# A change to a kernel

A Trainium2 kernel in raw Bass. Each change is traced through the code before it is run; then its result is given, and at the end why.

## The inputs

From the reference program:

~~~python
D_MODEL = 1024
BATCH = 1
SEQ = 256
DEPTH = 2
CHUNK = 64
N_MIXERS = 2
N_CONV_LAYERS = (DEPTH + 1) // 2
N_MLA_LAYERS = DEPTH // 2
CONV_WIDTH = 31
MLA_HEADS = 8
MLA_NOPE = 128
MLA_ROPE = 64
MLA_V = 128
MLA_Q_RANK = 384
MLA_KV_RANK = 256
ROPE_THETA = 10000.0
Q_BLOCK = 128
PEER_HEADS = 8
PEER_N_KEYS = 128
PEER_N_EXPERTS = PEER_N_KEYS * PEER_N_KEYS
PEER_D_QUERY = 256
PEER_TOPK = 16
PEER_TOKEN_BLOCK = 128
LN_EPS = 1e-5
RMS_EPS = 1e-6
DEEPNORM_ALPHA = (2 * DEPTH) ** 0.25
DEEPNORM_BETA = (8 * DEPTH) ** -0.25
kernel_name = 'hybrid_conv_mla_peer_deepnorm'
_drawn_inputs = setup_inputs
def setup_inputs(seed: int = 0) -> dict:
    key = jax.random.key(seed)
    ks = jax.random.split(key, 32)
    f32 = jnp.float32
    D, L, Lc, Lm = D_MODEL, DEPTH, N_CONV_LAYERS, N_MLA_LAYERS
    nrm = lambda k, shape, s: jax.random.normal(k, shape, f32) * s
    gain = lambda k, shape: 1.0 + 0.02 * jax.random.normal(k, shape, f32)
    x = jax.random.normal(ks[0], (BATCH, SEQ, D), f32)
    offsets = jax.random.randint(ks[1], (BATCH, 1), 0, 4096, dtype=jnp.int32)
    positions = offsets + jnp.arange(SEQ, dtype=jnp.int32)[None, :]
    return {
        'x': x,
        'positions': positions,
        'conv_w_in': nrm(ks[2], (Lc, D, 2 * D), D ** -0.5),
        'conv_b_in': nrm(ks[3], (Lc, 2 * D), 0.02),
        'conv_w_dw': nrm(ks[4], (Lc, CONV_WIDTH, D), CONV_WIDTH ** -0.5),
        'conv_b_dw': nrm(ks[5], (Lc, D), 0.02),
        'conv_ln_g': gain(ks[6], (Lc, D)),
        'conv_ln_b': nrm(ks[7], (Lc, D), 0.02),
        'conv_w_out': nrm(ks[8], (Lc, D, D), D ** -0.5 * DEEPNORM_BETA),
        'conv_b_out': nrm(ks[9], (Lc, D), 0.02),
        'mla_w_in': nrm(ks[10], (Lm, D, MLA_Q_RANK + MLA_KV_RANK + MLA_ROPE), D ** -0.5),
        'mla_q_norm': gain(ks[11], (Lm, MLA_Q_RANK)),
        'mla_kv_norm': gain(ks[12], (Lm, MLA_KV_RANK)),
        'mla_w_uq': nrm(ks[13], (Lm, MLA_Q_RANK, MLA_HEADS * (MLA_NOPE + MLA_ROPE)), MLA_Q_RANK ** -0.5),
        'mla_w_uk': nrm(ks[14], (Lm, MLA_KV_RANK, MLA_HEADS * MLA_NOPE), MLA_KV_RANK ** -0.5),
        'mla_w_uv': nrm(ks[15], (Lm, MLA_KV_RANK, MLA_HEADS * MLA_V), MLA_KV_RANK ** -0.5 * DEEPNORM_BETA),
        'mla_w_out': nrm(ks[16], (Lm, MLA_HEADS * MLA_V, D), (MLA_HEADS * MLA_V) ** -0.5 * DEEPNORM_BETA),
        'peer_w_q': nrm(ks[17], (L, D, PEER_HEADS * PEER_D_QUERY), D ** -0.5),
        'peer_sub_keys': nrm(ks[18], (L, 2, PEER_N_KEYS, PEER_D_QUERY // 2), (PEER_D_QUERY // 2) ** -0.5),
        'peer_u': nrm(ks[19], (L, PEER_N_EXPERTS, D), D ** -0.5),
        'peer_v': nrm(ks[20], (L, PEER_N_EXPERTS, D), DEEPNORM_BETA),
        'ln1_g': gain(ks[21], (L, D)),
        'ln1_b': nrm(ks[22], (L, D), 0.02),
        'ln2_g': gain(ks[23], (L, D)),
        'ln2_b': nrm(ks[24], (L, D), 0.02),
    }
def setup_inputs(seed=0):
    import zlib
    import numpy as np
    out = dict(_drawn_inputs(seed))
    spreads = {}
    factors = {'mla_q_norm': 8.0, 'mla_kv_norm': 8.0}
    for name, (base, spread) in spreads.items():
        noise = np.random.default_rng([zlib.crc32(name.encode()), seed]).standard_normal(out[name].shape)
        drawn = base * np.exp(spread * noise) if base else spread * noise
        out[name] = __import__('jax').numpy.asarray(drawn.astype(out[name].dtype))
    for name, factor in factors.items():
        out[name] = (out[name] * factor).astype(out[name].dtype)
    return out
~~~

## The kernel

This version passes the check below. Parts that the changes do not touch are left out, as marked.

~~~python
from contextlib import ExitStack
import concourse.bass as bass
from concourse import mybir
F32 = mybir.dt.float32
F32R = mybir.dt.float32r
F16 = mybir.dt.float16
I32 = mybir.dt.int32
U32 = mybir.dt.uint32
ACT = mybir.ActivationFunctionType
ALU = mybir.AluOpType
AX = mybir.AxisListType
P = 128
D = 1024
T = 256
HALVES = T // P
KD = D // P
DEPTH = 2
ALPHA = float((2 * DEPTH) ** 0.25)
LN_EPS = 1e-5
RMS_EPS = 1e-6
TAPS = 31
# ... lines 22 to 31 stand in the diff
KQ, KKV = Q_RANK // P, KV_RANK // P
CHUNK = 64
SCALE = float((NOPE + ROPE) ** -0.5)
MASKED = -1e30
PH = 8
NKEYS = 128
# ... lines 38 to 40 left out
RING = 3
BANKS = 4
EARLY = 40
# ... lines 44 to 47 left out
BATCH = 8
BATCHES = T // BATCH
# ... lines 50 to 56 stand in the diff
TRIG_AT = 56
WEIGHTS_AT = (94, 98, 102, 106, 110, 114)
STREAM = [("conv_in", 2 * KD), ("conv_out", KD), ("wq0", HP), ("u0", NKEYS), ("v0", NKEYS),
          ("mla_in", KQ + KKV + 1), ("mla_out", KD), ("wq1", HP), ("u1", NKEYS), ("v1", NKEYS)]
FIRST, BLOCKS = {}, {}
_g = 0
for _name, _n in STREAM:
    FIRST[_name], BLOCKS[_name] = _g, _n
# ... lines 65 to 77 stand in the diff
MLA_COLS = KQ + KKV + 1
LN_ROWS = [3, 2, 2, 2]
TAIL = 8
TURN_AFTER = 2
# ... lines 82 to 85 left out
for _n, _room in enumerate((91, 99, 107, 44, 52)):
    far("conv_out", RING + _n, _room)
for _n, _room in enumerate((64, 75, 83, 0)):
# ... lines 89 to 94 left out
            far(f"v{_layer}", _i, V_FAR[_k])
for _n, _room in enumerate((74, 82, 90, 12, 100)):
# ... lines 97 to 102 stand in the diff
    _home = ("far", FAR[_c]) if _c in FAR else _c % RING
    if _home in _last and (_c not in FAR or _last[_home] >= _c - 2 * (len(V_FAR) + RING)):
        USED_BEFORE[_c] = _last[_home] + 1
    _last[_home] = _c
def last_high(c):
    n = c - FIRST["v0"] if c < FIRST["mla_in"] else c - FIRST["v1"]
    return c + RING + max(0, n - GROW_FROM + 1) // GROW_EVERY
def bank_of(n):
# ... lines 111 to 117 stand in the diff
            return ctx.enter_context(nc.sbuf_tensor(name, shape, dtype))
        def sem(name):
            return ctx.enter_context(nc.semaphore(name))
# ... lines 121 to 123 left out
        raw = sb("raw", [P, RING, D])
        high = sb("high", [P, RING, D], F32R)
        low = sb("low", [P, RING, D], F32R)
        xT_high = sb("xT_high", [P, KD, T], F32R)
        xT_low = sb("xT_low", [P, KD, T], F32R)
        x = sb("x", [P, HALVES, D])
        aux = sb("aux", [P, 3 * D])
        iota = sb("iota", [P, P])
        ident = sb("ident", [P, P])
        ones = sb("ones", [P, P])
        index2 = sb("index2", [P, BATCHES, 2, BATCH, 2], F16)
        gate2 = sb("gate2", [P, BATCHES, 2, BATCH, 2], F16)
        iota16 = sb("iota16", [P, P], F16)
# ... lines 137 to 139 left out
        work = ctx.enter_context(nc.psum_tensor("work", [P, 4, 512], F32))
        y = ctx.enter_context(nc.psum_tensor("y", [P, 4, 512], F32))
        def room(slot, width, dtype=None):
            flat = big[:].rearrange("p b t -> p (b t)")[:, slot * T:slot * T + width]
# ... lines 144 to 158 stand in the diff
        top_v = room(80, HALVES * HP * TOPK)
# ... lines 160 to 200 left out
        uv_w = room(100, KKV * D).rearrange("p (k n) -> p k n", n=D)
        k_masked = room(108, 2 * T).rearrange("p (q t) -> p q t", q=2)
        landed = [sem(f"block_landed_{s}") for s in range(RING)]
        high_made = sem("high_made")
# ... lines 205 to 211 stand in the diff
        ln_in = [sem(f"ln_rows_in_{n}") for n in range(2 * DEPTH)]
# ... lines 213 to 215 left out
        consts = sem("constants_made")
# ... lines 217 to 222 left out
        xT_hi_ok = sem("xT_high_made")
        xT_lo_ok = sem("xT_low_made")
        y_half = sem("first_half_combined")
        var_ok = sem("variance_made")
        std_ok = sem("std_made")
# ... lines 228 to 245 stand in the diff
        expo_in = sem("gates_centred")
# ... lines 247 to 287 left out
        def high_at(c):
            if c in FAR:
                return far_homes[:, FAR[c]:FAR[c] + 4, :].rearrange("p b t -> p (b t)")
            return high[:, c % RING, :]
        def low_at(c):
# ... lines 293 to 298 stand in the diff
        def spread_gates(b):
# ... lines 300 to 305 left out
        def _(sp):
            def load(name, c):
                slot = c % RING
                src = blocks[name[:-1] if name[-1] in "01" else name]
# ... lines 310 to 320 stand in the diff
            for name, _ in STREAM:
                for c in range(max(FIRST[name], RING), end_of[name]):
                    sp.wait_ge(high_made, c - RING + 1)
                    sp.wait_ge(low_made[c % RING], c // RING)
                    load(name, c)
            sp.wait_ge(x_ready[0], 2 * DEPTH)
            sp.dma_start(out[0], x[:, 0, :]).then_inc(out_ok, 16)
            for part in range(PARTS):
                cols = slice(part * D // PARTS, (part + 1) * D // PARTS)
                sp.wait_ge(x_ready[1], PARTS * (2 * DEPTH - 1) + part + 1)
                sp.dma_start(out[1][:, cols], x[:, 1, cols]).then_inc(out_ok, 16)
            sp.wait_ge(out_ok, 16 * (1 + PARTS))
        def make_low(eng, ops, c):
            slot = c % RING
            eng.wait_ge(high_made, c + 1)
            ops.tensor_tensor(low_at(c), raw[:, slot, :], high_at(c).bitcast(F32),
                              ALU.subtract).then_inc(low_made[slot], 1)
        @block.gpsimd
        def _(pool):
            def low_stage(a, b):
                for c in range(a, b):
                    make_low(pool, nc.gpsimd, c)
            nc.gpsimd.iota(iota[:], [[1, P]], base=0, channel_multiplier=0,
                           allow_small_or_imprecise_dtypes=True).then_inc(consts, 1)
            nc.gpsimd.memset(ident[:], 0.0).then_inc(pool_fill, 1)
            nc.gpsimd.memset(rms_eps, RMS_EPS)
            nc.gpsimd.memset(ones[:], 1.0).then_inc(consts, 1)
            nc.gpsimd.memset(padded[:, :, 0:PAD], 0.0).then_inc(consts, 1)
# ... lines 349 to 355 stand in the diff
                if w >= 4:
                    pool.wait_ge(pool_step, w - 3)
                nc.gpsimd.tensor_tensor(total, products[:, w - 2, :] if w < 4 else total, product,
                                        ALU.add).then_inc(pool_step, 1)
# ... lines 360 to 365 stand in the diff
                low_stage(u0 + PICK_LOWS[1], u0 + EARLY + 4)
                if layer == 0:
                    pool.wait_ge(block_used, end_of["mla_in"])
                    nc.gpsimd.memset(mask, 0.0).then_inc(pool_fill, 1)
                    nc.gpsimd.memset(k_masked, 0.0).then_inc(consts, 1)
                    pool.wait_ge(pool_fill, 2)
                    nc.gpsimd.memset(mask[0:CHUNK, CHUNK:P], MASKED).then_inc(consts, 1)
                    nc.gpsimd.memset(mask[0:CHUNK, 3 * P - CHUNK:3 * P], MASKED).then_inc(consts, 1)
                    low_stage(FIRST["mla_out"] + RING, FIRST["wq1"] + LEAD["wq1"])
        @block.tensor
        def _(pe):
            def wait_low(c):
# ... lines 378 to 388 stand in the diff
                    if c >= full + RING:
# ... lines 390 to 397 stand in the diff
                                              start=(k == 0 and n == 0),
# ... lines 399 to 402 left out
            def project(name, lo=0, hi=None, splits=None):
                first = FIRST[name]
# ... lines 405 to 425 left out
            def turn_rows(dst, src, n):
                for j in range(n):
                    cols = slice(j * P, (j + 1) * P)
                    mm = nc.tensor.transpose(dst[:, cols], src[:, cols], ident[:])
                return mm
            def combine_block(a_slot, c, start, stop, halves=range(HALVES), sides=range(2)):
# ... lines 432 to 438 left out
                                                  start=(start and n == 0), stop=(stop and n == 2))
# ... lines 440 to 461 stand in the diff
                        pe.wait_ge(x_ready[0], n + 1)
                    elif h == 1 and k % PART == 0:
                        pe.wait_ge(x_ready[1], PARTS * n + k // PART + 1)
                    mm = nc.tensor.transpose(work[:, 2 * h + k // 4, (k % 4) * P:(k % 4 + 1) * P],
                                             x[:, h, k * P:(k + 1) * P], ident[:])
                    if k % PART == PART - 1:
                        mm.then_inc(x_turned, 1)
            def wait_xT(n):
                pe.wait_ge(xT_hi_ok, n)
# ... lines 471 to 505 stand in the diff
                    lead("mla_in", 1, 0, latents, LEAD_COLS, y[:, 0, :]).then_inc(lead_mm, 1)
# ... lines 507 to 510 left out
                    turn_rows(work[:, 0, :], lat_rows[:, 0, 0:LEAD_COLS], 4).then_inc(lat_turned, 1)
                    lead("mla_in", 1, 1, keys_, KV_RANK, y[:, 3, 0:KV_RANK])
                    pe.wait_ge(q_rows_ok, 2)
                    turn_rows(work[:, 1, :], lat_rows[:, 1, 0:LEAD_COLS], 4).then_inc(lat_turned, 1)
# ... lines 515 to 664 left out
        def _(act):
            A = nc.scalar.activation
            def load_table(function, n):
                A(warm[:, n:n + 1], ones[:, 0:1], function)
            rounded = [0]
            def make_high(c):
                assert c == rounded[0]
                rounded[0] += 1
                slot = c % RING
                act.wait_ge(landed[slot], 16 * (c // RING + 1))
                if c in USED_BEFORE:
                    act.wait_ge(block_used, USED_BEFORE[c])
                A(high_at(c), raw[:, slot, :], ACT.Copy).then_inc(high_made, 1)
            def highs_to(c):
                for n in range(rounded[0], c + 1):
                    make_high(n)
# ... lines 681 to 686 left out
            def ln_rows(n, rows=None):
                for r in rows or range(LN_ROWS[n]):
                    act.dma_start(aux[:, r * D:(r + 1) * D],
                                  ln_par[n, r:r + 1, :].to_broadcast([P, D])).then_inc(ln_in[n], 16)
            def std(n, h):
# ... lines 692 to 694 left out
                A(stats[:, 30 + h:31 + h], stats[:, 28 + h:29 + h], ACT.Sqrt).then_inc(std_ok, 1)
            def split_xT(n, h):
                for part in range(PARTS):
                    act.wait_ge(x_turned, PARTS * (HALVES * n + h) + part + 1)
                    A(xT_high[:, PART * part:PART * (part + 1), h * P:(h + 1) * P],
                      work[:, 2 * h + part, :].rearrange("p (k t) -> p k t", t=P),
                      ACT.Copy).then_inc(xT_hi_ok, 1)
            def norm_and_split(n, ready):
                std(n, 0)
                split_xT(n, 0)
# ... lines 705 to 776 stand in the diff
                    g0 = FIRST["mla_in"]
                    def rms(part, h, rank):
                        n = HALVES * part + h
                        A(lat_sq[:, 0:rank], y[:, 2 * h + part, 0:rank], ACT.Square,
# ... lines 781 to 784 left out
                        A(rms_root[:, n:n + 1], rms_sum[:, n:n + 1], ACT.Sqrt, bias=rms_eps,
                          scale=1.0 / rank).then_inc(rms_std, 1)
                        if part == 0:
                            act.wait_ge(rms_ok, h + 1)
                            A(lat_rows[:, h, 0:Q_RANK], y[:, 2 * h, 0:Q_RANK], ACT.Identity,
                              scale=rms_inv[:, n:n + 1]).then_inc(q_rows_ok, 1)
# ... lines 791 to 934 left out
        def _(dve):
            V = nc.vector
            count = [0]
            def step(ins):
                count[0] += 1
                ins.then_inc(v_step, 1)
                dve.wait_ge(v_step, count[0])
            def step_before(ins):
                count[0] += 1
                ins.then_inc(v_step, 1)
                if count[0] > 1:
                    dve.wait_ge(v_step, count[0] - 1)
            def low_stage(a, b):
                for c in range(a, b):
                    make_low(dve, V, c)
# ... lines 950 to 1169 left out
            def angles(stage):
# ... lines 1171 to 1185 left out
                else:
                    spare = turns_hi
                    step(V.tensor_scalar(angle, angle, 3.1415925, -3.1415925, ALU.min, ALU.max))
                    step(V.tensor_scalar(spare, angle, -1.0, None, ALU.mult))
# ... lines 1190 to 1258 stand in the diff
                        n = HALVES * part + h
                        dve.wait_ge(rms_std, n + 1)
                        return V.reciprocal(rms_inv[:, n:n + 1], rms_root[:, n:n + 1])
                    def key_rows(h):
                        step(invert(1, h))
                        V.tensor_scalar(lat_rows[:, h, LEAD_COLS:], y[:, 2 * h + 1, 0:KV_RANK],
                                        rms_inv[:, 2 + h:3 + h], None, ALU.mult).then_inc(kv_rows_ok, 1)
# ... lines 1266 to 1328 left out
                    def out_low(h):
                        dve.wait_ge(att_h, h + 1)
                        V.tensor_tensor(xT_low[:, h, :], work[:, 3, 0:T],
                                        xT_high[:, h, :].bitcast(F32), ALU.subtract).then_inc(att_l, 1)
# ... lines 1333 to 1342 left out
                            out_low(h - 1)
# ... lines 1344 to 1352 stand in the diff
                low_stage(FIRST[f"wq{layer}"] + LEAD[f"wq{layer}"], end_of[f"wq{layer}"] + RING)
# ... lines 1354 to 1367 left out
    for _ in range(2):
        scale = 2.0 ** (10 - math.floor(math.log2(rest)))
# ... lines 1370 to 1373 left out
def kernel(x, positions, conv_w_in, conv_b_in, conv_w_dw, conv_b_dw, conv_ln_g, conv_ln_b,
# ... lines 1375 to 1380 left out
    arr = {k: np.asarray(v) for k, v in dict(
        x=x, positions=positions, conv_w_in=conv_w_in, conv_b_in=conv_b_in, conv_w_dw=conv_w_dw,
        conv_b_dw=conv_b_dw, conv_ln_g=conv_ln_g, conv_ln_b=conv_ln_b, conv_w_out=conv_w_out,
        conv_b_out=conv_b_out, mla_w_in=mla_w_in, mla_q_norm=mla_q_norm, mla_kv_norm=mla_kv_norm,
        mla_w_uq=mla_w_uq, mla_w_uk=mla_w_uk, mla_w_uv=mla_w_uv, mla_w_out=mla_w_out,
        peer_w_q=peer_w_q, peer_sub_keys=peer_sub_keys, peer_u=peer_u, peer_v=peer_v,
# ... lines 1387 to 1398 left out
    xr = arr["x"][0]
    w_in = arr["conv_w_in"][0]
    conv_in = stationary(w_in).reshape(2, KD, P, D).transpose(1, 0, 2, 3).reshape(2 * KD, P, D)
    conv_par = np.concatenate(
# ... lines 1403 to 1408 stand in the diff
    mla_in = np.concatenate([moving(np.concatenate(
        [w[:, :Q_RANK], np.tile(w[:, r0:r0 + half], 2), np.tile(w[:, r0 + half:r0 + ROPE], 2)], axis=1)),
        moving(w[:, Q_RANK:r0])])
    uq = arr["mla_w_uq"][0].reshape(Q_RANK, HEADS, NOPE + ROPE)
# ... lines 1413 to 1415 left out
    w_uq = uq.reshape(12, KQ, P, P).transpose(2, 0, 1, 3)
    w_uk = arr["mla_w_uk"][0].reshape(KKV, P, HEADS, P).transpose(1, 2, 0, 3)
    w_uv = arr["mla_w_uv"][0].reshape(KKV, P, D).transpose(1, 0, 2)
    freq = (1.0 / (np.float32(10000.0) ** (np.arange(0, ROPE, 2, dtype=np.float32)
                                           / np.float32(ROPE)))).astype(np.float32)
    mla_par = np.concatenate([per_channel(arr["mla_q_norm"][0]), per_channel(arr["mla_kv_norm"][0]),
                              np.tile(freq, 4)[:, None]], axis=1)
    ln_par = np.stack([np.stack([arr["ln1_g"][0], arr["ln1_b"][0], arr["conv_b_out"][0]]),
# ... lines 1424 to 1427 left out
    ins = {
        "x_rows": xr.reshape(HALVES, P, D),
# ... lines 1430 to 1435 stand in the diff
        "w_uq": w_uq, "w_uk": w_uk, "w_uv": w_uv,
        "conv_in": conv_in,
        "conv_out": arr["conv_w_out"][0].reshape(KD, P, D),
# ... lines 1439 to 1445 left out
    ins = {k: np.ascontiguousarray(v) for k, v in ins.items()}
# ... lines 1447 to 1455 left out
~~~

## The check

Each version is built for the chip and then run in the instruction-level simulator with its race detector on. The run must end, and the outputs must be finite and agree with the reference within bounds. A version can fail by a data race, a semaphore race, a deadlock, NaN or inf, wrong values, a read of memory that it has not written, or a refusal by the build. The simulator fills memory that was never written with NaN and refuses most reads of bytes that still belong to an earlier tile.

## Change 1, to the kernel above

~~~diff
--- before.py
+++ after.py
@@ -22,10 +22,15 @@
 PAD = TAPS - 1
 ROW = PAD + T + 2
 PE_CHUNKS = (5, 6)
-DVE_CHUNKS = ((0, 1), (2, 3, 4))
 POOL_CHUNK = 7
+DIAG_LOADS = 4
+LANES = ((0, 1), (2, 3))
+SHARED, SHARED_TAPS = 4, 22
+AHEAD = 12
+GLU_AT = {28: 2, 42: 3, 56: 4, 70: 5, 84: 6, 98: 7}
 PRODUCTS = 6
-GLU_AT = {3: 5, 6: 6, 11: 7}
+GROUPS = 4
+PER_GROUP = KD // GROUPS
 HEADS = 8
 NOPE, ROPE = 128, 64
 Q_RANK, KV_RANK = 384, 256
@@ -50,7 +55,6 @@
 PER_BATCH = 2
 GATE_SCALE = 2.0 ** 15
 assert EARLY + PER_BATCH * BATCHES <= NKEYS
-DIAGONALS = 2
 OUT_HIGHS = (0, 1, 2, 3, 4, 5, 7, 8)
 OUT_LAG, OUT_WHOLE, OUT_TURN = 2, 2, 3
 ANGLES_AT = (16, 24, 32, 40)
@@ -65,13 +69,15 @@
     _g += _n
 LEAD = {"wq0": 4, "mla_in": KQ + KKV + 1, "wq1": 4}
 LEAD_COLS = 512
-PROJECTED = {"conv_in": 0, "wq0": 2 * KD}
+PROJECTED = {"wq0": KD}
 PROJECTED["u0"] = PROJECTED["wq0"] + HP - LEAD["wq0"]
 PROJECTED["wq1"] = PROJECTED["u0"] + NKEYS
 PROJECTED["u1"] = PROJECTED["wq1"] + HP - LEAD["wq1"]
 PARTS = 2
 PART = KD // PARTS
-SPLITS_BEFORE = [PARTS + KD + HALVES * PARTS * _n for _n in range(2 * DEPTH - 1)]
+X_PARTS = 4
+X_PART = KD // X_PARTS
+SPLITS_BEFORE = [X_PARTS + HALVES * GROUPS + HALVES * PARTS * _n for _n in range(2 * DEPTH - 1)]
 C_BIN, C_BDW, C_LNG, C_LNB, C_TAPS = 0, 2 * KD, 3 * KD, 4 * KD, 5 * KD
 CONV_COLS = 5 * KD + KD * TAPS
 M_FREQ = KQ + KKV
@@ -97,6 +103,7 @@
     far("mla_out", RING + _n, _room)
 for _n, _room in enumerate((112, 120, 0, 20)):
     far("wq1", _n, _room)
+OUT_LOWS_POOL = [FIRST["conv_out"] + _n for _n in (2, 3, 5, 6)] + [FIRST["wq0"] + _n for _n in (1, 3)]
 USED_BEFORE = {}
 _last = {}
 for _c in range(_g):
@@ -111,7 +118,7 @@
     return (n + RING) % BANKS
 def gated_tokens(n):
     return min(T, BATCH * ((n - EARLY) // PER_BATCH + 1))
-def program(nc, x_rows, x_cols, positions, conv_par, mla_par, ln_par, keys, w_uq, w_uk, w_uv,
+def program(nc, x_rows, x_cols, positions, conv_par, diag, mla_par, ln_par, keys, w_uq, w_uk, w_uv,
             blocks, out):
     with ExitStack() as ctx:
         def sb(name, shape, dtype=F32):
@@ -144,15 +151,14 @@
             return flat if dtype is None else flat.bitcast(dtype)
         xT_in = room(0, KD * T).rearrange("p (k t) -> p k t", k=KD)
         conv_p = room(8, CONV_COLS)
-        value = room(44, KD * T).rearrange("p (k t) -> p k t", k=KD)
         value_gate = room(52, KD * T).rearrange("p (k t) -> p k t", k=KD)
         padded = room(14, KD * ROW).rearrange("p (k t) -> p k t", k=KD)
         conv = room(24, KD * T).rearrange("p (k t) -> p k t", k=KD)
-        squares = room(32, KD * T).rearrange("p (k t) -> p k t", k=KD)
-        diagonals = room(60, len(PE_CHUNKS) * TAPS * P).rearrange("p (c w n) -> p c w n", w=TAPS, n=P)
+        rows_n = room(32, HALVES * D).rearrange("p (h n) -> p h n", h=HALVES)
+        row_stats = room(10, 64)
+        diagonals = room(60, len(PE_CHUNKS) * TAPS * P).rearrange("p (c m) -> p c m", m=TAPS * P)
         products = room(0, PRODUCTS * T).rearrange("p (s t) -> p s t", t=T)
         pool_sums = room(40, 2 * T).rearrange("p (s t) -> p s t", s=2)
-        mean_c, var_c, std_c, rstd_c = (room(40 + n, T) for n in range(4))
         keysT = room(73, 2 * NKEYS).rearrange("p (s n) -> p s n", s=2)
         queryT = room(112, HP * T).rearrange("p (j t) -> p j t", j=HP)
         scores = room(96, HALVES * HP * NKEYS).rearrange("p (j n) -> p j n", n=NKEYS)
@@ -205,7 +211,11 @@
         low_made = [sem(f"low_made_{s}") for s in range(RING)]
         block_used = sem("block_used")
         emptied = sem("emptied")
-        xT_in_ok = [sem(f"xT_input_in_{part}") for part in range(PARTS)]
+        xT_in_ok = [sem(f"xT_input_in_{part}") for part in range(X_PARTS)]
+        first_landed = sem("first_half_block_landed")
+        first_high = sem("first_half_block_high")
+        first_low = sem("first_half_block_low")
+        diag_in = [sem(f"diagonals_in_{c}") for c in range(len(PE_CHUNKS))]
         conv_par_in = sem("conv_parameters_in")
         keys_in = sem("keys_in")
         x_in = sem("x_in")
@@ -228,18 +238,17 @@
         v_step = sem("vector_step")
         glu_ok = sem("glu_made")
         conv_done = sem("conv_done")
-        diag_ok = sem("diagonals_made")
         product_ok = sem("tap_products_made")
         pool_step = sem("pool_step")
         pool_conv = sem("conv_on_pool")
         pe_conv = sem("conv_on_tensor_engine")
         pe_conv_ok = sem("conv_on_tensor_engine_copied")
-        stat_mm = sem("column_sums_made")
-        mean_ok = sem("centred")
-        sq_ok = sem("squares_made")
+        rows_mm = sem("conv_rows_transposed")
+        rows_seen = sem("conv_rows_measured")
         cvar_ok = sem("conv_variance_made")
         cstd_ok = sem("conv_std_made")
         norm_ok = sem("conv_normalised")
+        cols_mm = sem("conv_columns_transposed")
         silu_ok = sem("silu_made")
         score_mm = sem("scores_made")
         score_ok = sem("scores_copied")
@@ -293,6 +302,12 @@
             if c in FAR:
                 return far_homes[:, FAR[c] + 4:FAR[c] + 8, :].rearrange("p b t -> p (b t)")
             return low[:, c % RING, :]
+        def group_bank(h, g):
+            bank = ((work[:, 0, :], y[:, 2, :], work[:, 1, :], y[:, 3, :]),
+                    (work[:, 2, :], work[:, 0, :], work[:, 3, :], work[:, 1, :]))[h][g]
+            return bank[:, 0:PER_GROUP * P].rearrange("p (k t) -> p k t", t=P)
+        def row_bank(h, k):
+            return work[:, 2 * h + k // PART, k % PART * P:(k % PART + 1) * P]
         def tap(k, w):
             at = C_TAPS + k * TAPS + w
             return conv_p[:, at:at + 1]
@@ -310,11 +325,13 @@
                 if name[-1] in "01":
                     src = src[int(name[-1])]
                 sp.dma_start(raw[:, slot, :], src[c - FIRST[name]]).then_inc(landed[slot], 16)
-            for part in range(PARTS):
-                ks = slice(PART * part, PART * (part + 1))
+            for part in range(X_PARTS):
+                ks = slice(X_PART * part, X_PART * (part + 1))
                 sp.dma_start(xT_in[:, ks, :], x_cols[:, ks, :]).then_inc(xT_in_ok[part], 16)
-                if part == 0:
-                    load("conv_in", 0)
+                if part < 2:
+                    cols = slice(part * D // 2, (part + 1) * D // 2)
+                    sp.dma_start(raw[:, 0, cols], blocks["conv_in"][0][:, cols]).then_inc(
+                        (first_landed, landed[0])[part], 16)
             sp.dma_start(conv_p, conv_par).then_inc(conv_par_in, 16)
             for g in range(1, RING):
                 load("conv_in", g)
@@ -349,7 +366,14 @@
             pool.wait_ge(pool_fill, 1)
             nc.gpsimd.affine_select(out=ident[:], in_=ident[:], compare_op=ALU.not_equal, fill=1.0,
                                     base=0, pattern=[[-1, P]], channel_multiplier=1).then_inc(consts, 1)
-            low_stage(0, FIRST["conv_out"] + 2 * RING)
+            left, right = slice(0, D // 2), slice(D // 2, D)
+            pool.wait_ge(first_high, 1)
+            nc.gpsimd.tensor_tensor(low[:, 0, left], raw[:, 0, left], high[:, 0, left].bitcast(F32),
+                                    ALU.subtract).then_inc(first_low, 1)
+            pool.wait_ge(high_made, 1)
+            nc.gpsimd.tensor_tensor(low[:, 0, right], raw[:, 0, right], high[:, 0, right].bitcast(F32),
+                                    ALU.subtract).then_inc(low_made[0], 1)
+            low_stage(1, FIRST["conv_out"] + 1)
             for w in range(2, TAPS):
                 pool.wait_ge(product_ok, w + 1)
                 total, product = pool_sums[:, w % 2, :], products[:, w % PRODUCTS, :]
@@ -360,6 +384,8 @@
             pool.wait_ge(pool_step, TAPS - 2)
             nc.gpsimd.tensor_tensor(conv[:, POOL_CHUNK, :], pool_sums[:, 0, :], pool_sums[:, 1, :],
                                     ALU.add).then_inc(pool_conv, 1)
+            for c in OUT_LOWS_POOL:
+                make_low(pool, nc.gpsimd, c)
             for layer in range(DEPTH):
                 u0 = FIRST[f"u{layer}"]
                 low_stage(u0 + RING, u0 + PICK_LOWS[0])
@@ -378,11 +404,17 @@
                 pe.wait_ge(low_made[c % RING], c // RING + 1)
             def project_block(name, c, splits=None, release=False):
                 first = FIRST[name]
-                wait_low(c)
+                if c > 0:
+                    wait_low(c)
                 if name[0] == "u":
                     out_ = work[:, bank_of(c - first), 0:T]
                     if c >= first + BANKS:
                         pe.wait_ge(emptied, c - BANKS + 1 - first + PROJECTED[name])
+                elif name == "conv_in":
+                    out_ = work[:, c % BANKS, 0:T]
+                    if c >= BANKS:
+                        chunk, gate = divmod(c - BANKS, 2)
+                        pe.wait_ge(emptied if gate else glu_ok, chunk + 1)
                 else:
                     out_ = work[:, c % RING, 0:T]
                     full = first + LEAD.get(name, 0)
@@ -390,8 +422,12 @@
                         pe.wait_ge(emptied, c - RING + 1 - full + PROJECTED[name])
                 w_high, w_low = high_at(c), low_at(c)
                 for k in range(KD):
-                    if splits is not None and k % PART == 0:
-                        wait_xT(splits + k // PART)
+                    if splits is not None and k % X_PART == 0:
+                        wait_xT(splits + k // X_PART)
+                        if k == 0:
+                            pe.wait_ge(first_low, 1)
+                        elif k == PART:
+                            wait_low(c)
                     cols = slice(k * P, (k + 1) * P)
                     for n, (w, m) in enumerate(((w_high, xT_high), (w_high, xT_low), (w_low, xT_high))):
                         mm = nc.tensor.matmul(out_, w[:, cols], m[:, k, :],
@@ -440,22 +476,24 @@
                 if HALVES - 1 in halves and 1 in sides:
                     mm.then_inc(block_used, 1)
                 return mm
-            def combine_second_half(part, norm, blocks, turn_after):
+            def combine_second_half(part, norm, blocks, turn_after, wait_block=None):
                 for n in blocks:
+                    if wait_block is not None:
+                        wait_block(n)
                     mm = part(n, (1,), (0,))
                 mm.then_inc(y_left, 1)
                 for i, n in enumerate(blocks):
                     if i == turn_after and norm < 2 * DEPTH - 1:
                         turn_half(norm, 0)
                     part(n, (1,), (1,))
-            def combine_tail(first, norm, wait_block, whole):
+            def combine_tail(first, norm, wait_block, whole, wait_half=None):
                 def part(n, halves, sides=range(2)):
                     return combine_block(n, first + n, whole and n == 0, n == TAIL - 1, halves, sides)
                 for n in range(TAIL):
                     wait_block(first + n)
                     mm = part(n, (0,))
                 mm.then_inc(y_half, 1)
-                combine_second_half(part, norm, range(TAIL), TURN_AFTER)
+                combine_second_half(part, norm, range(TAIL), TURN_AFTER, wait_half)
             def turn_half(n, h):
                 for k in range(KD):
                     if h == 0 and k == 0:
@@ -471,35 +509,50 @@
                 pe.wait_ge(xT_lo_ok, n)
             project("conv_in", splits=1)
             pe.wait_ge(consts, 4)
-            def chunk_sum(col, src, k, n):
-                return nc.tensor.matmul(work[:, 3, col:col + T], ones[:], src[:, k, :],
-                                        start=(n == 0), stop=(n == KD - 1))
+            def to_rows(k):
+                for h in range(HALVES):
+                    mm = nc.tensor.transpose(row_bank(h, k), conv[:, k, h * P:(h + 1) * P], ident[:])
+                return mm
+            def to_columns(h, part):
+                pe.wait_ge(norm_ok, PARTS * h + part + 1)
+                for k in range(PART * part, PART * (part + 1)):
+                    g, n = divmod(k, PER_GROUP)
+                    mm = nc.tensor.transpose(group_bank(h, g)[:, n, :], rows_n[:, h, k * P:(k + 1) * P], ident[:])
+                    if n == PER_GROUP - 1:
+                        mm.then_inc(cols_mm, 1)
             for c, k in enumerate(PE_CHUNKS):
                 pe.wait_ge(glu_ok, k + 1)
+                pe.wait_ge(diag_in[c], 16 * DIAG_LOADS)
                 for w in range(TAPS):
-                    pe.wait_ge(diag_ok, c * TAPS + w + 1)
-                    mm = nc.tensor.matmul(y[:, c, 0:T], diagonals[:, c, w, :], padded[:, k, w:w + T],
-                                          start=(w == 0), stop=(w == TAPS - 1))
+                    mm = nc.tensor.matmul(y[:, c, 0:T], diagonals[:, c, w * P:(w + 1) * P],
+                                          padded[:, k, w:w + T], start=(w == 0), stop=(w == TAPS - 1))
                 mm.then_inc(pe_conv, 1)
-            by_vector = [k for chunks in DVE_CHUNKS for k in chunks]
-            order = by_vector[:2] + list(PE_CHUNKS) + by_vector[2:] + [POOL_CHUNK]
-            for n, k in enumerate(order):
-                if k == POOL_CHUNK:
-                    pe.wait_ge(pool_conv, 1)
-                elif k in PE_CHUNKS:
-                    pe.wait_ge(pe_conv_ok, PE_CHUNKS.index(k) + 1)
-                else:
-                    pe.wait_ge(conv_done, by_vector.index(k) + 1)
-                mm = chunk_sum(0, conv, k, n)
-            mm.then_inc(stat_mm, 1)
-            for k in range(KD):
-                pe.wait_ge(sq_ok, k + 1)
-                mm = chunk_sum(T, squares, k, k)
-            mm.then_inc(stat_mm, 1)
+            pe.wait_ge(emptied, KD)
+            pe.wait_ge(glu_ok, KD)
+            pe.wait_ge(conv_done, SHARED + 1)
+            for k in range(SHARED + 1):
+                to_rows(k)
+            pe.wait_ge(pe_conv_ok, 1)
+            to_rows(PE_CHUNKS[0]).then_inc(rows_mm, 1)
+            pe.wait_ge(rows_seen, 1)
+            pe.wait_ge(pool_conv, 1)
+            to_rows(POOL_CHUNK)
+            pe.wait_ge(pe_conv_ok, 2)
+            to_rows(PE_CHUNKS[1]).then_inc(rows_mm, 1)
             def wait_conv(c):
+                n = c - FIRST["conv_out"]
                 wait_low(c)
-                wait_xT(PARTS + c - FIRST["conv_out"] + 1)
-            combine_tail(FIRST["conv_out"], 0, wait_conv, True)
+                if n % PER_GROUP == 0:
+                    wait_xT(X_PARTS + n // PER_GROUP + 1)
+                if n == 2:
+                    to_columns(0, 1)
+                elif n in (4, 5):
+                    to_columns(1, n - 4)
+            def wait_conv_half(n):
+                if n % PER_GROUP == 0:
+                    wait_xT(X_PARTS + GROUPS + n // PER_GROUP + 1)
+            to_columns(0, 0)
+            combine_tail(FIRST["conv_out"], 0, wait_conv, True, wait_conv_half)
             for layer in range(DEPTH):
                 if layer == 1:
                     latents, keys_ = range(0, 4), range(4, LEAD["mla_in"])
@@ -705,72 +758,78 @@
                 highs_to(ready)
                 std(n, 1)
                 split_xT(n, 1)
-            act.wait_ge(xT_in_ok[0], 16)
-            for part in range(PARTS):
-                if part > 0:
-                    make_high(0)
-                    act.wait_ge(xT_in_ok[part], 16)
-                ks = slice(PART * part, PART * (part + 1))
+            def round_x(part):
+                ks = slice(X_PART * part, X_PART * (part + 1))
+                act.wait_ge(xT_in_ok[part], 16)
                 A(xT_high[:, ks, :], xT_in[:, ks, :], ACT.Copy).then_inc(xT_hi_ok, 1)
-            for g in range(1, RING):
-                make_high(g)
+            left, right = slice(0, D // 2), slice(D // 2, D)
+            round_x(0)
+            act.wait_ge(first_landed, 16)
+            A(high[:, 0, left], raw[:, 0, left], ACT.Copy).then_inc(first_high, 1)
+            round_x(1)
+            act.wait_ge(landed[0], 16)
+            A(high[:, 0, right], raw[:, 0, right], ACT.Copy).then_inc(high_made, 1)
+            rounded[0] = 1
+            for part in range(2, X_PARTS):
+                round_x(part)
+            highs_to(RING - 1)
             act.wait_ge(conv_par_in, 16)
             act.wait_ge(consts, 4)
-            def diagonal(n):
-                c, w = n // TAPS, n % TAPS
-                at = C_TAPS + PE_CHUNKS[c] * TAPS + w
-                A(diagonals[:, c, w, :], ident[:], ACT.Identity,
-                  scale=conv_p[:, at:at + 1]).then_inc(diag_ok, 1)
+            def load_diagonals(n):
+                c, part = divmod(n, DIAG_LOADS)
+                edges = [(part + i) * TAPS // DIAG_LOADS * P for i in range(2)]
+                act.dma_start(diagonals[:, c, edges[0]:edges[1]],
+                              diag[:, c, edges[0]:edges[1]]).then_inc(diag_in[c], 16)
             for t in range(2 * KD):
-                if t - RING in range(HALVES):
-                    h = t - RING
+                chunk, gate = divmod(t, 2)
+                if t == RING or t == RING + 2:
+                    h = (t - RING) // 2
                     act.dma_start(x[:, h, :], x_rows[h]).then_inc(x_in, 16)
-                elif t - RING - HALVES in range(LN_ROWS[0]):
-                    ln_rows(0, [t - RING - HALVES])
+                elif t in (13, 14, 15):
+                    ln_rows(0, [t - 13])
+                elif 4 <= t < 13 and t != RING + 2:
+                    load_diagonals(t - 4 - (t > RING + 2))
                 act.wait_ge(block_used, t + 1)
-                chunk, gate = t // 2, t % 2
-                bias = conv_p[:, C_BIN + gate * KD + chunk:C_BIN + gate * KD + chunk + 1]
-                dst = value_gate if gate else value
-                A(dst[:, chunk, :], work[:, t % RING, 0:T], ACT.Sigmoid if gate else ACT.Identity,
-                  bias=bias).then_inc(emptied, 1)
+                if gate:
+                    bias = conv_p[:, C_BIN + KD + chunk:C_BIN + KD + chunk + 1]
+                    A(value_gate[:, chunk, :], work[:, t % BANKS, 0:T], ACT.Sigmoid,
+                      bias=bias).then_inc(emptied, 1)
                 make_high(t + RING)
-                for n in range(DIAGONALS * t, DIAGONALS * (t + 1)):
-                    diagonal(n)
-            highs_to(FIRST["conv_out"] + 2 * RING - 1)
             act.wait_ge(glu_ok, POOL_CHUNK + 1)
             for w in range(TAPS):
-                if w in (8, 16):
+                if w == 8:
                     make_high(rounded[0])
                 if w >= PRODUCTS:
                     act.wait_ge(pool_step, 1 if w == PRODUCTS else max(2, w - PRODUCTS - 1))
                 bias = conv_p[:, C_BDW + POOL_CHUNK:C_BDW + POOL_CHUNK + 1] if w == 0 else 0.0
                 A(products[:, w % PRODUCTS, :], padded[:, POOL_CHUNK, w:w + T], ACT.Identity,
                   bias=bias, scale=tap(POOL_CHUNK, w)).then_inc(product_ok, 1)
-                n = DIAGONALS * 2 * KD + w
-                if n < len(PE_CHUNKS) * TAPS:
-                    diagonal(n)
+            load_table(ACT.Sqrt, 0)
             for c, k in enumerate(PE_CHUNKS):
                 act.wait_ge(pe_conv, c + 1)
                 A(conv[:, k, :], y[:, c, 0:T], ACT.Identity,
                   bias=conv_p[:, C_BDW + k:C_BDW + k + 1]).then_inc(pe_conv_ok, 1)
             act.dma_start(keysT, keys[0]).then_inc(keys_in, 16)
-            for k in range(KD):
-                act.wait_ge(mean_ok, k + 1)
-                A(squares[:, k, :], conv[:, k, :], ACT.Square).then_inc(sq_ok, 1)
-            load_table(ACT.Sqrt, 0)
             act.wait_ge(cvar_ok, 1)
-            A(std_c, var_c, ACT.Sqrt).then_inc(cstd_ok, 1)
+            A(row_stats[:, 54:56], row_stats[:, 52:54], ACT.Sqrt).then_inc(cstd_ok, 1)
             load_table(ACT.Silu, 1)
-            for k in range(KD + 1):
-                if k < KD:
-                    act.wait_ge(norm_ok, k + 1)
-                    A(squares[:, k, :], conv[:, k, :], ACT.Silu,
-                      bias=conv_p[:, C_LNB + k:C_LNB + k + 1],
-                      scale=conv_p[:, C_LNG + k:C_LNG + k + 1]).then_inc(silu_ok, 1)
-                if k > 0:
-                    act.wait_ge(silu_ok, k)
-                    A(xT_high[:, k - 1, :], squares[:, k - 1, :], ACT.Copy).then_inc(xT_hi_ok, 1)
-            act.wait_ge(pool_conv, 1)
+            def silu(h, g):
+                act.wait_ge(cols_mm, GROUPS * h + g + 1)
+                for k in range(PER_GROUP * g, PER_GROUP * (g + 1)):
+                    chunk = group_bank(h, g)[:, k % PER_GROUP, :]
+                    ins = A(chunk, chunk, ACT.Silu,
+                            bias=conv_p[:, C_LNB + k:C_LNB + k + 1],
+                            scale=conv_p[:, C_LNG + k:C_LNG + k + 1])
+                ins.then_inc(silu_ok, 1)
+                act.wait_ge(silu_ok, GROUPS * h + g + 1)
+                ks = slice(PER_GROUP * g, PER_GROUP * (g + 1))
+                A(xT_high[:, ks, h * P:(h + 1) * P], group_bank(h, g), ACT.Copy).then_inc(xT_hi_ok, 1)
+            for g in range(GROUPS):
+                silu(0, g)
+            make_high(rounded[0])
+            make_high(rounded[0])
+            for g in range(GROUPS):
+                silu(1, g)
             highs_to(FIRST["wq0"] + LEAD["wq0"] - 1)
             for layer in range(DEPTH):
                 if layer == 1:
@@ -1190,69 +1249,109 @@
                     step(V.tensor_tensor(spare, spare, angle, ALU.max))
                     V.tensor_scalar(turns, spare, -1.0, 1.5707963267948966, ALU.mult,
                                     ALU.add).then_inc(ang_ok, 1)
-            for part in range(PARTS):
-                ks = slice(PART * part, PART * (part + 1))
+            dve.wait_ge(consts, 4)
+            V.tensor_copy(iota16[:], iota[:])
+            for part in range(X_PARTS):
+                ks = slice(X_PART * part, X_PART * (part + 1))
                 dve.wait_ge(xT_hi_ok, part + 1)
                 V.tensor_tensor(xT_low[:, ks, :], xT_in[:, ks, :], xT_high[:, ks, :].bitcast(F32),
                                 ALU.subtract).then_inc(xT_lo_ok, 1)
-            dve.wait_ge(consts, 4)
-            V.tensor_copy(iota16[:], iota[:])
             dve.wait_ge(conv_par_in, 16)
             def glu(k):
-                dve.wait_ge(emptied, 2 * k + 2)
-                V.tensor_tensor(padded[:, k, PAD:PAD + T], value[:, k, :], value_gate[:, k, :],
-                                ALU.mult).then_inc(glu_ok, 1)
-            for g, chunks in enumerate(DVE_CHUNKS):
-                for k in chunks:
-                    glu(k)
-                sums = [y[:, 2 + (n // 2 + g) % 2, n % 2 * T:(n % 2 + 1) * T] for n in range(len(chunks))]
-                for w in range(TAPS):
-                    if g == 1 and w in GLU_AT:
-                        glu(GLU_AT[w])
-                    for k, total in zip(chunks, sums):
-                        if w == 0:
-                            dve.wait_ge(glu_ok, k + 1)
-                            ins = V.tensor_scalar(total, padded[:, k, 0:T], tap(k, 0),
-                                                  conv_p[:, C_BDW + k:C_BDW + k + 1],
-                                                  ALU.mult, ALU.add)
-                        else:
-                            ins = V.scalar_tensor_tensor(conv[:, k, :] if w == TAPS - 1 else total,
-                                                         padded[:, k, w:w + T], tap(k, w), total,
-                                                         ALU.mult, ALU.add)
-                        if w < TAPS - 1:
-                            step_before(ins)
-                        else:
-                            ins.then_inc(conv_done, 1)
-                    if w == TAPS - 2:
+                dve.wait_ge(emptied, k + 1)
+                V.scalar_tensor_tensor(padded[:, k, PAD:PAD + T], work[:, 2 * k % BANKS, 0:T],
+                                       conv_p[:, C_BIN + k:C_BIN + k + 1], value_gate[:, k, :],
+                                       ALU.add, ALU.mult).then_inc(glu_ok, 1)
+            def tap_sum(k, w, total, start, dst):
+                if start:
+                    dve.wait_ge(glu_ok, k + 1)
+                    bias = conv_p[:, C_BDW + k:C_BDW + k + 1] if w == 0 else None
+                    return V.tensor_scalar(dst, padded[:, k, w:w + T], tap(k, w), bias, ALU.mult,
+                                           ALU.add if w == 0 else ALU.bypass)
+                return V.scalar_tensor_tensor(dst, padded[:, k, w:w + T], tap(k, w), total,
+                                              ALU.mult, ALU.add)
+            def total_of(lane, n):
+                return y[:, 2 + lane, n % 2 * T:(n % 2 + 1) * T]
+            def chunk_of(lane, i):
+                n, w = divmod(i, TAPS)
+                if n < len(LANES):
+                    return LANES[n][lane], w, n
+                return SHARED, w + (0, SHARED_TAPS)[lane], n
+            lengths = (2 * TAPS + SHARED_TAPS, 2 * TAPS + TAPS - SHARED_TAPS)
+            done = [0, 0]
+            def next_tap(lane):
+                if sum(done) in GLU_AT:
+                    glu(GLU_AT[sum(done)])
+                k, w, n = chunk_of(lane, done[lane])
+                start = done[lane] % TAPS == 0
+                total = total_of(lane, n)
+                done[lane] += 1
+                if w == TAPS - 1 and k != SHARED:
+                    dve.wait_ge(v_step, count[0])
+                    tap_sum(k, w, total, start, conv[:, k, :]).then_inc(conv_done, 1)
+                else:
+                    step_before(tap_sum(k, w, total, start, conv[:, k, :] if w == TAPS - 1 else total))
+            glu(0)
+            for _ in range(AHEAD):
+                next_tap(0)
+                dve.wait_ge(v_step, count[0])
+            glu(1)
+            while done[0] < lengths[0] or done[1] < lengths[1]:
+                for lane in (1, 0):
+                    if done[lane] < lengths[lane]:
+                        next_tap(lane)
+                    else:
                         dve.wait_ge(v_step, count[0])
-            dve.wait_ge(pe_conv_ok, len(PE_CHUNKS))
-            dve.wait_ge(pool_conv, 1)
-            make_low(dve, V, FIRST["conv_out"] + 2 * RING)
-            dve.wait_ge(stat_mm, 1)
-            step(V.tensor_scalar(mean_c, work[:, 3, 0:T], 1.0 / D, None, ALU.mult))
-            for k in range(KD):
-                V.tensor_tensor(conv[:, k, :], conv[:, k, :], mean_c, ALU.subtract).then_inc(mean_ok, 1)
-            make_low(dve, V, FIRST["conv_out"] + 2 * RING + 1)
-            dve.wait_ge(stat_mm, 2)
-            V.tensor_scalar(var_c, work[:, 3, T:2 * T], 1.0 / D, LN_EPS, ALU.mult,
+            dve.wait_ge(v_step, count[0])
+            V.tensor_tensor(conv[:, SHARED, :], conv[:, SHARED, :], total_of(0, 2),
+                            ALU.add).then_inc(conv_done, 1)
+            def measure_rows(h, g):
+                bank = work[:, 2 * h + PER_GROUP * g // PART, :]
+                at, col = PER_GROUP * g % PART * P, 24 * h + 6 * g
+                return V.bn_stats(row_stats[:, col:col + 6], bank[:, at:at + PER_GROUP * P])
+            dve.wait_ge(x_in, 16 * HALVES)
+            dve.wait_ge(ln_in[0], 16 * LN_ROWS[0])
+            dve.wait_ge(rows_mm, 1)
+            for g in range(GROUPS - 1):
+                for h in range(HALVES):
+                    last = measure_rows(h, g)
+            last.then_inc(rows_seen, 1)
+            make_low(dve, V, FIRST["conv_out"] + 1)
+            dve.wait_ge(rows_mm, 2)
+            for h in range(HALVES):
+                last = measure_rows(h, GROUPS - 1)
+            step(last)
+            for h in range(HALVES):
+                last = V.bn_aggr(row_stats[:, 48 + 2 * h:50 + 2 * h], row_stats[:, 24 * h:24 * h + 24])
+            step(last)
+            V.tensor_scalar(row_stats[:, 52:54], row_stats[:, 49:52:2], LN_EPS, None,
                             ALU.add).then_inc(cvar_ok, 1)
             dve.wait_ge(cstd_ok, 1)
-            step(V.reciprocal(rstd_c, std_c))
-            for k in range(KD + 2):
-                if k < KD:
-                    V.tensor_tensor(conv[:, k, :], conv[:, k, :], rstd_c, ALU.mult).then_inc(norm_ok, 1)
-                if k >= 2:
-                    dve.wait_ge(xT_hi_ok, PARTS + k - 1)
-                    V.tensor_tensor(xT_low[:, k - 2, :], squares[:, k - 2, :],
-                                    xT_high[:, k - 2, :].bitcast(F32),
-                                    ALU.subtract).then_inc(xT_lo_ok, 1)
-            dve.wait_ge(x_in, 16 * HALVES)
-            dve.wait_ge(ln_in[0], 16 * LN_ROWS[0])
+            step(V.reciprocal(row_stats[:, 56:58], row_stats[:, 54:56]))
+            for h in range(HALVES):
+                for part in range(PARTS):
+                    cols = slice(part * D // PARTS, (part + 1) * D // PARTS)
+                    V.tensor_scalar(rows_n[:, h, cols], work[:, 2 * h + part, :],
+                                    row_stats[:, 48 + 2 * h:49 + 2 * h], row_stats[:, 56 + h:57 + h],
+                                    ALU.subtract, ALU.mult).then_inc(norm_ok, 1)
+            def conv_low(h, g):
+                dve.wait_ge(xT_hi_ok, X_PARTS + GROUPS * h + g + 1)
+                at = (slice(None), slice(PER_GROUP * g, PER_GROUP * (g + 1)), slice(h * P, (h + 1) * P))
+                V.tensor_tensor(xT_low[at], group_bank(h, g), xT_high[at].bitcast(F32),
+                                ALU.subtract).then_inc(xT_lo_ok, 1)
+            for g in range(GROUPS):
+                conv_low(0, g)
+            make_low(dve, V, FIRST["conv_out"] + 4)
+            for g in range(GROUPS):
+                conv_low(1, g)
+            make_low(dve, V, FIRST["conv_out"] + 7)
             def scale_x(h):
                 step(V.scalar_tensor_tensor(x[:, h, :], x[:, h, :], ALPHA, aux[:, 2 * D:3 * D],
                                             ALU.mult, ALU.add))
             scale_x(0)
-            low_stage(FIRST["wq0"], FIRST["wq0"] + 2)
+            scale_x(1)
+            make_low(dve, V, FIRST["wq0"])
+            make_low(dve, V, FIRST["wq0"] + 2)
             for layer in range(DEPTH):
                 if layer == 1:
                     def invert(part, h):
@@ -1344,9 +1443,6 @@
                     out_low(HEADS - 1)
                 n, end = 2 * layer, end_of[("conv_out", "mla_out")[layer]]
                 layer_norm(n, 0, end, bias_in=(layer == 0))
-                if layer == 0:
-                    low_stage(FIRST["wq0"] + 2, FIRST["wq0"] + LEAD["wq0"])
-                    scale_x(1)
                 split_xT(n, 0)
                 layer_norm(n, 1, end, bias_in=(layer == 0))
                 split_xT(n, 1)
@@ -1403,6 +1499,10 @@
         [per_channel(arr["conv_b_in"][0]), per_channel(arr["conv_b_dw"][0]),
          per_channel(arr["conv_ln_g"][0]), per_channel(arr["conv_ln_b"][0]),
          arr["conv_w_dw"][0].reshape(TAPS, KD, P).transpose(2, 1, 0).reshape(P, KD * TAPS)], axis=1)
+    w_dw = arr["conv_w_dw"][0].reshape(TAPS, KD, P)
+    diag = np.zeros((P, len(PE_CHUNKS), TAPS, P), np.float32)
+    for c, k in enumerate(PE_CHUNKS):
+        diag[np.arange(P), c, :, np.arange(P)] = w_dw[:, k, :].T
     w = arr["mla_w_in"][0]
     half = ROPE // 2
     r0 = Q_RANK + KV_RANK
@@ -1430,6 +1530,7 @@
         "x_cols": xr.reshape(T, KD, P).transpose(2, 1, 0),
         "positions": arr["positions"].reshape(1, T),
         "conv_par": conv_par,
+        "diag": diag.reshape(P, len(PE_CHUNKS), TAPS * P),
         "mla_par": mla_par,
         "ln_par": ln_par,
         "keys": arr["peer_sub_keys"].transpose(0, 3, 1, 2),
~~~

### Trace

1. Hunks in order.
 - Constants: LANES, SHARED, AHEAD, GLU_AT, GROUPS=4, X_PARTS=4. PROJECTED["wq0"] becomes 8 and SPLITS_BEFORE starts at 4+8=12.
 - OUT_LOWS_POOL = blocks 18,19,21,22,25,27. `diag` is a new input.
 - Rooms: `value`, `squares`, `mean_c` go; `rows_n` takes 32-40, `row_stats` slot 10. New semaphores; `group_bank`, `row_bank`.
 - SP: x in four parts, block 0 in halves. Pool: block 0 lows in halves, fewer lows.
 - PE: conv_in on four banks; row and column transposes replace column sums.
 - ACT: diagonals by DMA, gates only, silu in PSUM.
 - DVE: GLU from PSUM, two tap lanes, bn_stats, `conv_low`, re-dealt lows. Host builds `diag`.

2. Rooms (256 columns each). conv_p is 288 wide: columns 2048-2336. row_stats is 2560-2624; padded starts at 3584. padded holds 8*288=2304, ending at slot 23; conv is 24-32, rows_n 32-40, pool_sums 40-42, value_gate 52-60, diagonals 7936 columns, 60-91. conv_out far homes are 91, 99, 107, 44, 52. Block 19's home 91 touches no diagonal. Does block 23's home 52 overwrite live gates? ACT has passed `act.wait_ge(glu_ok, POOL_CHUNK + 1)` long before it, so every GLU read is over.

3. Block 0. `first_landed` and `landed[0]` are separate, so neither wait can be met by the other DMA. PE at k=0 waits `first_low`, which follows `first_high`; k=0..3 use columns 0-511. At k=4 `wait_low(c)` covers the right half. `rounded[0] = 1` keeps highs_to from rounding block 0 again. Load 3 waits high_made 1 and low_made[0] 1, both from the second halves. Closed.

4. conv_in banks. c=4 writes bank 0 after glu_ok 1, c=5 bank 1 after emptied 1, c=15 bank 3 after emptied 6. glu(k) reads bank 2k%4 after emptied k+1, and ACT posts that after block_used 2k+2, so the value block is finished. A cycle? c=14 needs glu(5), which needs c=11, which needs emptied 4 from c=7. It always goes backwards, and no tap waits on PE.

5. Diagonals. t=4,6,...,12 give n=0..7; edges are 0,7,15,23,31 taps times 128. PE waits 64 on each chunk's own semaphore, so the full width is written. The host fills [p,c,w,p] with tap w of channel p. keysT in slot 73 loads only after ACT has waited for both pe_conv increments.

6. Tap lanes. Lane 0 runs 12 taps alone with full waits; then lanes alternate 1,0. step_before waits for count-1 after each issue, so when a lane returns, its previous op is complete. First round: lane 1 is op 13, lane 0 op 14 (waits 13), lane 1 op 15 reads op 13's total. A last tap waits for the whole count and is uncounted; that lane's next total lies in the other half of the bank. Lane lengths are 84 and 71: after 71 rounds lane 0 stands at 83, and the 72nd round takes the else wait first. Lane 1's shared part runs w=22..30; lane 0's w=0..21. The final wait precedes the add, which has one PSUM input. glu(2) comes at sum 28, before lane 0 reaches 31; glu(3) at 42, before lane 1's 31 at sum 74; glu(4) at 56. sum(done) passes every integer.

7. Is the starting tap legal at w=22, with scalar `None` and `ALU.bypass`? It names an explicit pass-through second op. The Trainium skill does not say how the builder takes it; no printed line shows a conflict.

8. Row statistics. PE waits emptied 8, glu_ok 8 and conv_done 5 before writing banks 0-3. DVE measures groups 0-2 after rows_mm 1. Chunks 7 and 6 then go into banks 1 and 3; could they collide with these reads? `pe.wait_ge(rows_seen, 1)` is posted by the last read, and the Trainium skill's VectorE queue is strict FIFO. Each half has four 256-wide groups, 24 columns; aggregates are 48-51, `49:52:2` picks the variances 49 and 51. Sums, reciprocal and aggregates are each separated by step, cvar_ok or cstd_ok.

9. Column banks. (0,0) work0, (0,1) y2, (0,2) work1, (0,3) y3; (1,0) work2, (1,1) work0, (1,2) work3, (1,3) work1. to_columns(0,0) waits norm_ok 1, which released work0's rows; (0,1) waits norm_ok 2 for work1. to_columns(1,0) at n=4 reuses work0: the n=0 wait_xT(5) needs conv_low(0,0). At n=5 it reuses work1: wait_xT(7) at n=4 covered group 2. DVE reads a bank only after ACT's copy raised xT_hi_ok, and ACT returns to it only after PE has refilled it. The Trainium skill's PSUM collision rule (two engines on one bank and quadrant) is kept. Half 1 writes xT columns 128-255 while half 0 is read from 0-127.

10. Half 1 sums. wait_conv_half(6) asks wait_xT(12), all eight groups, before turn_half(0,0) uses work0 and work1. Later SPLITS_BEFORE starts at 12, agreeing.

11. Lows. Blocks 16-27: Pool makes 16,18,19,21,22,25,27; DVE 17,20,23,24,26: each once. low_made[0] mixes Pool and DVE at 21, 24, 27. Can 27 come before 24? Load 27 waits low_made[0] for 9, which includes 24, and high 27 needs that load. Slot 2 passes from Pool's 14 to DVE's 17 under the same load rule.

12. Deadlock across engines. High 19 at w=8 needs low 16, made before Pool's taps. Load 20 needs low 17, which DVE makes before normalising. High 20 and 21 follow silu(0,3), whose columns PE issued at n=2, needing only lows 16-18. PE n=4 needs low 20, made after conv_low(0,3); n=5 needs low 21; high 22 follows silu(1,3), whose columns PE issues at n=5. No cycle. wq0's homes are on a left-out line; four rooms match its four lead blocks.

13. Removed waits. `act.wait_ge(pool_conv, 1)` protected products before room 0 is reused. PE now waits pool_conv before rows_mm 2, which precedes norm, columns and silu, so the order survives. x and ln rows are waited for before scale_x.

14. Weighing: no printed line yields a fault. The riskiest new access is the column transposes into work0 and work1, closed by the wait_xT calls at n=0 and n=4. What remains is builder acceptance of the bypass form and unprinted lines. The forecast is a pass.

Verdict before the run: it passes the check (chance of passing: 80 in 100).

### Result

The version passed the check.

## Why change 1 passed

A near version failed with a data race:

~~~text
PsumBankConflict: PSUM bank conflict (core 0): Activation READ(work) and the earlier PE WRITE(work) both use PSUM bank 0, partitions 0-31, and nothing orders them: the earlier instruction is PE instruction #466 and engine Activation is only synchronized with PE instructions through #464.
Prior Instruction I-2633 :  PE Matmult out=[dt.float32@work_set+384:[[2048, 128], [1, 128]]] in=[dt.float32@ident_set:[[128, 128], [1, 128]], dt.float32@big_set+8576:[[32768, 128], [1, 128]]] start_tensor_calc=True stop_tensor_calc=True is_transpose=True tile_size=(128, 128) tile_position=(0, 0)  update:S[conv_columns_transposed]++1
[cut]
~~~

From that version to this one:

~~~diff
--- before.py
+++ after.py
@@ -304,7 +304,7 @@
             return low[:, c % RING, :]
         def group_bank(h, g):
-            at = PER_GROUP * g % PART * P
-            return work[:, 2 * h + PER_GROUP * g // PART, at:at + PER_GROUP * P].rearrange(
-                "p (k t) -> p k t", t=P)
+            bank = ((work[:, 0, :], y[:, 2, :], work[:, 1, :], y[:, 3, :]),
+                    (work[:, 2, :], work[:, 0, :], work[:, 3, :], work[:, 1, :]))[h][g]
+            return bank[:, 0:PER_GROUP * P].rearrange("p (k t) -> p k t", t=P)
         def row_bank(h, k):
             return work[:, 2 * h + k // PART, k % PART * P:(k % PART + 1) * P]
@@ -517,6 +517,7 @@
                 pe.wait_ge(norm_ok, PARTS * h + part + 1)
                 for k in range(PART * part, PART * (part + 1)):
-                    mm = nc.tensor.transpose(row_bank(h, k), rows_n[:, h, k * P:(k + 1) * P], ident[:])
-                    if k % PER_GROUP == PER_GROUP - 1:
+                    g, n = divmod(k, PER_GROUP)
+                    mm = nc.tensor.transpose(group_bank(h, g)[:, n, :], rows_n[:, h, k * P:(k + 1) * P], ident[:])
+                    if n == PER_GROUP - 1:
                         mm.then_inc(cols_mm, 1)
             for c, k in enumerate(PE_CHUNKS):
@@ -546,6 +547,6 @@
                 if n == 2:
                     to_columns(0, 1)
-                elif n in (4, 6):
-                    to_columns(1, n // 2 - 2)
+                elif n in (4, 5):
+                    to_columns(1, n - 4)
             def wait_conv_half(n):
                 if n % PER_GROUP == 0:
@@ -816,5 +817,6 @@
                 act.wait_ge(cols_mm, GROUPS * h + g + 1)
                 for k in range(PER_GROUP * g, PER_GROUP * (g + 1)):
-                    ins = A(row_bank(h, k), row_bank(h, k), ACT.Silu,
+                    chunk = group_bank(h, g)[:, k % PER_GROUP, :]
+                    ins = A(chunk, chunk, ACT.Silu,
                             bias=conv_p[:, C_LNB + k:C_LNB + k + 1],
                             scale=conv_p[:, C_LNG + k:C_LNG + k + 1])
~~~

The easiest place to break is the column transposes, where PE fills PSUM while ACT applies Silu to groups already transposed. `cols_mm` is raised once per group of two chunks, so ACT may start group 0 while PE is still transposing group 1.

In the near version `group_bank` and `row_bank` put two groups in one bank: groups 0 and 1 of half 0 both lay in `work[:, 0, :]`. Its message shows that: a PE transpose to `work_set+384`, the last quarter of bank 0, which is chunk 3 and raises `conv_columns_transposed`, against an Activation read of bank 0 synchronized with PE only through #464. The access was likely Silu or the copy on group 0.

Here the tuple `((work[:, 0, :], y[:, 2, :], work[:, 1, :], y[:, 3, :]),` gives each group of half 0 its own bank, and half 1 likewise. Where half 1 reuses banks 0 and 1, `wait_xT(X_PARTS + n // PER_GROUP + 1)` at n=0 and n=4 holds PE until DVE has read groups 0 and 2 of half 0.

The rule is in the PSUM skill page and the message alike: two engines may not touch one bank and quadrant unordered, even at different columns.

On a chip. No chip run of this version is shown, and a pass in the simulator leaves that open.

The trace in hindsight. The forecast was right. Step 9 decided it: it lists a bank per group and finds the waits that free `work` banks 0 and 1 for half 1. It did not say that one bank per group is needed because `cols_mm` rises per group, and its claim "DVE reads a bank only after ACT's copy raised xT_hi_ok" holds by `conv_low`.

Step 6's count holds: rounds start after AHEAD=12 taps, so 71 rounds leave lane 0 at 83 and lane 1 finished at 71, and the 72nd round takes lane 1's else wait first. Step 1's "fewer lows" is right only for the stretch before Pool's taps, 17 blocks against 22; with `OUT_LOWS_POOL` Pool makes 23 of the lows up to block 27, against 22 before. Nothing later rests on it, and step 11 lists the blocks correctly.

The pass settles step 7's doubt about `ALU.bypass` with `None` for the build and simulator, and step 12's unprinted wq0 homes for this run.

To carry over. When PE hands PSUM results to another engine in groups, with an increment per group, check that no two groups in flight share a bank, and that each reused bank is freed by a wait on its last reader.
